# A change to a kernel

A Trainium2 kernel in raw Bass. Each change is traced through the code before it is run; then its result is given, and at the end why.

## The inputs

From the reference program:

~~~python
D_MODEL = 1024
BATCH = 1
SEQ = 512
DEPTH = 2
N_META = 16
N_EVEN = (DEPTH + 1) // 2
N_ODD = DEPTH // 2
LRU_WIDTH = D_MODEL // 2
LRU_HEADS = 4
LRU_HEAD_DIM = LRU_WIDTH // LRU_HEADS
CONV_WIDTH = 4
LRU_C = 8.0
MLA_HEADS = 8
MLA_NOPE = 64
MLA_ROPE = 32
MLA_V = 64
MLA_Q_RANK = D_MODEL // 4
MLA_KV_RANK = D_MODEL // 8
ATTN_BLOCK = 128
EVEN_IN = 2 * LRU_WIDTH + MLA_Q_RANK + MLA_KV_RANK + MLA_ROPE
EVEN_MIX = LRU_WIDTH + MLA_HEADS * MLA_V
RET_HEADS = 4
RET_QK_DIM = D_MODEL // RET_HEADS
RET_V_DIM = 2 * RET_QK_DIM
RET_CHUNK = 128
RET_IN = 2 * RET_HEADS * RET_QK_DIM + 2 * RET_HEADS * RET_V_DIM
RET_MIX = RET_HEADS * RET_V_DIM
D_FF = 4 * D_MODEL
ROPE_BASE = 10000.0
DN_ALPHA = (2 * DEPTH) ** 0.25
DN_BETA = (8 * DEPTH) ** -0.25
EPS = 1e-5
NEG_INF = -1e30
N_MIXERS = 2
N_CONV_LAYERS = (DEPTH + N_MIXERS - 1) // N_MIXERS
N_ATTN_LAYERS = DEPTH // N_MIXERS
CONV_WIDTH_2 = 3
N_HEADS = 16
KV_LATENT = 128
N_IDX_HEADS = 8
IDX_DIM = 64
TOPK_MAX = 256
def setup_inputs(seed=0):
    out = dict(first_inputs(seed))
    for name, value in second_inputs(seed + 1).items():
        if name != "x":
            out[name + "_2"] = value
    return out
def setup_inputs(seed=0):
    import zlib
    import numpy as np
    out = dict(_drawn_inputs(seed))
    spreads = {}
    factors = {'ev_b_rg_a': 8.0,
     'ev_b_rg_x': 8.0,
     'ev_q_norm_g': 8.0,
     'ev_kv_norm_g': 8.0,
     'kv_norm_g_2': 8.0,
     'kidx_ln_g_2': 8.0,
     'kidx_ln_b_2': 8.0,
     'router_bg_2': 8.0,
     'router_be_2': 7.974}
    for name, (base, spread) in spreads.items():
        noise = np.random.default_rng([zlib.crc32(name.encode()), seed]).standard_normal(out[name].shape)
        drawn = base * np.exp(spread * noise) if base else spread * noise
        out[name] = __import__('jax').numpy.asarray(drawn.astype(out[name].dtype))
    for name, factor in factors.items():
        out[name] = (out[name] * factor).astype(out[name].dtype)
    return out
~~~

## The kernel

This version passes the check below. Parts that the changes do not touch are left out, as marked.

~~~python
import math
from contextlib import ExitStack, nullcontext
import numpy as np
import concourse.bass as bass
from concourse import mybir
F = mybir.dt.float32
FR = mybir.dt.float32r
U = mybir.dt.uint32
I = mybir.dt.int32
ALU = mybir.AluOpType
ACT = mybir.ActivationFunctionType
AX = mybir.AxisListType.X
# ... lines 13 to 16 left out
SENT = -3.0e38
NSLOT = 5
# ... lines 19 to 21 left out
CAP = 64
NOV = 15
NB = 64 + NOV
NG = 4
BIG = 4096.0
# ... lines 27 to 29 left out
GROWS = ["ln1_g_2", "ln1_b_2", "ln2_g_2", "ln2_b_2"]
class Signal:
# ... lines 32 to 35 left out
    def mark(self, *keys, by=1):
        self.n += by
        for k in keys:
            self.at[k] = self.n
        return self.sem, by
    def land(self, *keys):
        return self.mark(*keys, by=16)
# ... lines 43 to 48 left out
        return key in self.at
class Rehearsal:
    def quiet(self, *a, **k):
# ... lines 52 to 58 stand in the diff
    def If(self, cond):
        return nullcontext()
class Engine:
# ... lines 62 to 66 left out
    def wait_ge(self, sem, n):
        if not self.real or self.seen.get(sem.name, 0) >= n:
            return
        assert n > 0, sem.name
        self.e.wait_ge(sem, n)
        self.seen[sem.name] = n
    def mm(self, o, l, r, start, stop):
        return self.e.matmul(o, l, r, start=start, stop=stop, skip_group_check=True)
# ... lines 75 to 82 left out
    def cp(self, o, i):
        return self.e.tensor_copy(o, i)
    def tt(self, o, a, b, op):
        return self.e.tensor_tensor(o, a, b, op)
    def ts(self, o, a, s1, s2, op0, op1=None):
        if op1 is None:
            return self.e.tensor_scalar(o, a, s1, None, op0)
        return self.e.tensor_scalar(o, a, s1, s2, op0, op1)
    def stt(self, o, a, s, b, op0, op1):
        return self.e.scalar_tensor_tensor(out=o, in0=a, scalar=s, in1=b, op0=op0, op1=op1)
# ... lines 93 to 96 left out
    def rsum(self, o, i):
        return self.e.reduce_sum(o, i, AX)
    def rmax(self, o, i):
        return self.e.reduce_max(o, i, AX)
    def scan(self, o, a, b):
        return self.e.tensor_tensor_scan(o, a, b, 0.0, ALU.mult, ALU.add)
    def dma(self, o, i):
        return self.e.dma_start(o, i)
# ... lines 105 to 111 left out
    def take(self, e, key):
        i = self.n % len(self.places)
        self.n += 1
        if self.holder[i] is not None:
            self.emptied(e, self.holder[i])
        self.holder[i] = key
        self.where[key] = self.places[i]
        return self.places[i]
    def drain(self, e):
        for i, key in enumerate(self.holder):
# ... lines 122 to 124 left out
def program(nc, A, out):
    ctx = ExitStack()
    with ctx:
# ... lines 128 to 131 left out
        ring = sb("ring", [128, NSLOT, 2048])
# ... lines 133 to 138 left out
        HX = place("hx", 8192, F, 0)
# ... lines 140 to 144 left out
        cst = sb("cst", [128, 1024])
        vrow = sb("vrow", [128, 128])
        VT = sb("VT", [128, 128])
        sm = sb("small", [128, 512])
        smu = sb("smallu", [128, 320], U)
        ps = ctx.enter_context(nc.psum_tensor("ps", [128, 4096], F))
        class Arena:
            def __init__(self, at=0):
                self.at = at
            def take(self, *dims):
                n = 1
                for d in dims:
                    n *= d
                v = AR[:, self.at:self.at + n]
                self.at += n
                assert self.at <= ARC, self.at
                if len(dims) == 2:
                    v = v.rearrange("p (a b) -> p a b", a=dims[0])
                if len(dims) == 3:
# ... lines 164 to 173 stand in the diff
            return ap.rearrange("p (a b) -> p a b", a=2)
        def split(u, T, p0=0, p1=128):
# ... lines 176 to 191 left out
        Xd = nc.dram_tensor("x_rows", (512, 1024), F, kind="Internal").ap()
        Yd = nc.dram_tensor("y_rows", (1024, 1024), F, kind="Internal").ap()
        Bd = nc.dram_tensor("bias_rows", (16, 640), F, kind="Internal").ap()
        const_in, vrow_in, x_in, rope_in, gate_in, grow_in = (
            signal(n + "_in") for n in ("const", "vrow", "x", "rope", "gate", "grow"))
        rot_in, decay_in, gb_in, bias_in, norm_in, rows_out, lut_in, lut_out, out_done = (
            signal(n) for n in ("rot_in", "decay_in", "gb_in", "bias_in", "norm_in", "rows_out", "lut_in", "lut_out",
                               "out_done"))
        slot_in = [signal(f"slot{i}_in") for i in range(NSLOT)]
        more_in = [signal(f"more{i}_in") for i in range(7)]
# ... lines 202 to 206 left out
        summed, turned, gated, normed, scored, weighed, ranked, upped, downed = (
            signal("pe_" + n) for n in
            ("summed", "turned", "gated", "normed", "scored", "weighed", "ranked", "upped", "downed"))
        act_emptied, dve_emptied = signal("act_emptied"), signal("dve_emptied")
        w_hi, w_lo, x_hi, x_lo, x_lo_pool = (signal(n) for n in ("w_hi", "w_lo", "x_hi", "x_lo", "x_lo_pool"))
        dve_init, dve_lru, dve_ln, dve_soft, dve_rot, dve_ret, dve_rows, dve_dsa, dve_route, dve_moe = (
            signal("dve_" + n) for n in
            ("init", "lru", "ln", "soft", "rot", "ret", "rows", "dsa", "route", "moe"))
        act_lru, act_ln, act_soft, act_ret, act_rows, act_dsa, act_moe = (
            signal("act_" + n) for n in ("lru", "ln", "soft", "ret", "rows", "dsa", "moe"))
        pool_lru, pool_ln, pool_rot, pool_rows, pool_moe = (
            signal("pool_" + n) for n in ("lru", "ln", "rot", "rows", "moe"))
        ov_pe, ov_act, ov_dve, ov_pool = ([signal(f"ov_{n}{l}") for l in range(2)] for n in ("pe", "act", "dve", "pool"))
# ... lines 220 to 226 left out
        U_ = {}
# ... lines 228 to 236 left out
        LOADS = []
# ... lines 238 to 275 left out
        FIRST = [len(LOADS)]
# ... lines 277 to 283 left out
        def load(e, n):
            srcs, _ = LOADS[n]
# ... lines 286 to 325 left out
        def dense(e, stage, cols, K, rhs, T, units, pair=True):
# ... lines 327 to 336 left out
            def by_lower(p, k, kn, kg, u, key):
                _, xl, _, ev = rhs(kg + k)
# ... lines 339 to 382 left out
        rb, onehot, lut = ar.take(16)[0:32], ar.take(2, 320)[0:32], ar.take(2, 320)[0:16]
        def start_sp(e):
            e.dma(cst[:, 0:768], A["c_mats"]).then_inc(*const_in.land())
            e.dma(cst[:, 768:1024], A["c_onesn"]).then_inc(*const_in.land("all"))
            X = A["x"][0]
# ... lines 388 to 411 left out
        def start_act(e):
            e.wait_ge(*dve_init["vrow"])
            r = 0
            for name, n in VROWS:
                a = A[name]
                a = a if len(a.shape) == 2 else a[0]
                if name == "ev_conv_w" or name == "conv_k_2":
                    src = a.rearrange("w (r c) -> (w r) c", c=128)
                else:
                    src = a.rearrange("l (r c) -> (l r) c", c=128)
# ... lines 422 to 435 left out
        def start_dve(e):
# ... lines 437 to 441 left out
            for f in range(8):
# ... lines 443 to 445 left out
                if f % 2 == 0:
                    e.wait_ge(*turned["x", f])
                    e.cp(hT[:, f, :], U_["x", f][:, 0:T1]).then_inc(*dve_emptied.mark(("x", f)))
                e.wait_ge(*x_hi["x", f])
                e.tt(HS[:, 1, f, :], hT[:, f, :], HS[:, 0, f, :].bitcast(F), ALU.subtract).then_inc(*x_lo.mark(("x", f)))
            e.wait_ge(*turned["vt"])
            e.cp(VT[:, :], U_["vt"][:, 0:128]).then_inc(*dve_emptied.mark("vt"))
            e.wait_ge(*summed["lut"])
            e.cp(lut, halves(U_["lut"][0:16, :])[:, :, 0:320]).then_inc(*dve_emptied.mark("lut"))
            e.wait_ge(*dve_emptied["vt"])
        def start_pool(e):
            e.wait_ge(*dve_init["eps"])
            e.wait_ge(*const_in["all"])
# ... lines 459 to 465 stand in the diff
        pR = ar.take(4, T1 + 3)
# ... lines 467 to 971 left out
        def half_x(l, hf):
            T = span(2 * l)[1]
            return lambda k: (BR[:, 0, k, 0:T], BR[:, 1, k, 0:T], x_hi["ff", l, hf, k], x_lo["ff", l, hf, k])
        def mlp_pe(e, units, l):
            for hf in range(2):
                T = span(2 * l)[1]
# ... lines 978 to 980 left out
        def mlp_act(e, l):
            T = span(2 * l)[1]
# ... lines 983 to 1000 left out
        def mlp_dve(e, l):
            T = span(2 * l)[1]
# ... lines 1003 to 1252 left out
        X = ar.take(4, 1024)
# ... lines 1254 to 1260 stand in the diff
            return bass.AP(a.tensor, off, [[0, parts], [1, n]])
        def backwards(a):
            (p, _), (_, n) = a.ap
            return bass.AP(a.tensor, a.offset + n - 1, [[p, 128], [-1, n]])
        def grid(a, *dims):
            return bass.AP(a.tensor, a.offset, [a.ap[0]] + [list(d) for d in dims])
        def rows_x(l):
            if l == 0:
                return lambda k: (HS[:, 0, k, 16:T1], HS[:, 1, k, 16:T1], x_hi["ln", 3, k], x_lo_pool["ln", 3, k])
            return lambda k: (HS[:, 0, k, 16:T1], HS[:, 1, k, 16:T1], x_hi["rows", k], x_lo["rows", k])
# ... lines 1271 to 1342 left out
        def centred(key, t):
            return act_rows["centred", key, t] if t % 2 else dve_rows["centred", key, t]
# ... lines 1345 to 1353 left out
        def factors(key, f):
            l, kind = key
# ... lines 1356 to 1368 left out
        def turn_dve(e, key, parts):
            for f in range(0, 8, 2):
                g, b = factors(key, f)
                e.wait_ge(*turned["x", key, 3, f])
                e.ts(xT(f), turn_bank(key, f), g, b, ALU.mult, ALU.add).then_inc(
                    *dve_emptied.mark(("bank", key, f // 2), ("xT", key, f)))
            if parts:
                for f in range(8):
                    e.wait_ge(*x_hi["rows", f])
                    e.tt(HS[:, 1, f, 16:T1], xT(f), HS[:, 0, f, 16:T1].bitcast(F), ALU.subtract).then_inc(
# ... lines 1379 to 1394 stand in the diff
                e.wait_ge(*ev)
            e.dma(GB[:, 0, :], spread(A[GROWS[2 * kind]], 1024 * l, 1024)).then_inc(*gb_in.land())
            e.dma(GB[:, 1, :], spread(A[GROWS[2 * kind + 1]], 1024 * l, 1024)).then_inc(*gb_in.land(key))
# ... lines 1398 to 1405 left out
        def finish_dve(e, l):
            for t in range(4):
                bn(e, t, 1)
                mean_dve(e, t, (l, 0))
# ... lines 1410 to 1417 stand in the diff
            bb = bias_row()
            e.wait_ge(*turned["turn", l, 6])
            e.dma(bb[:, 0:8], spread(A["router_bg_2"], 8 * l, 8)).then_inc(*bias_in.land())
            e.dma(bb[:, 8:72], spread(A["router_be_2"], 64 * l, 64)).then_inc(*bias_in.land(l))
            if l == 0:
                load_gb(e, (0, 0), summed[("proj", 0), 7])
            else:
                load_gb(e, (1, 0), pool_rows["x", 1, 3])
# ... lines 1426 to 1461 left out
        def conv_dve(e):
            for m in CMS:
# ... lines 1464 to 1466 left out
                if m >= 16:
# ... lines 1468 to 1477 left out
                    for j in (1, 2):
                        e.wait_ge(*dve_rows.now)
                        e.stt(v, ub[:, i, j:j + 512], vec("conv_k_2", 8 * j + f), v, ALU.mult, ALU.add).then_inc(
                            *dve_rows.mark(("conv", f)))
                if m < 8:
                    e.wait_ge(*summed["conv", m])
                    e.wait_ge(*dve_rows["conv", m])
                    e.tt(v, v, U_["conv", m][:, 0:512], ALU.mult).then_inc(*dve_emptied.mark(("conv", m)))
                    e.wait_ge(*x_hi["conv", m])
                    e.tt(YS[:, 1, m, 0:512], v, YS[:, 0, m, 0:512].bitcast(F), ALU.subtract).then_inc(
# ... lines 1488 to 1495 stand in the diff
            proj_dve(e, 0, 8)
            finish_dve(e, 0)
# ... lines 1498 to 1504 stand in the diff
        madd = ar.take(4, 512)
# ... lines 1506 to 1533 left out
        def tok_out(key, t, n):
            return U_[key, t // 2][:, 512 * (t % 2):512 * (t % 2) + n]
# ... lines 1536 to 1663 left out
        def dsa_dve(e):
# ... lines 1665 to 1696 left out
            for i in range(1, 4):
# ... lines 1698 to 1712 left out
                src = sc
                e.wait_ge(*dve_dsa["sc", i])
                for r in range(16):
# ... lines 1716 to 1719 left out
                    src = wk
# ... lines 1721 to 1752 left out
            for k in range(16):
                e.wait_ge(*x_hi["dsa", k])
                H_ = (HS, YS)[k // 8]
                e.tt(H_[:, 1, k % 8, 0:512], oT[k], H_[:, 0, k % 8, 0:512].bitcast(F), ALU.subtract).then_inc(
                    *x_lo.mark(("dsa", k)))
            proj_dve(e, 1, 16)
            finish_dve(e, 1)
        def dsa_pool(e):
            for h in range(16):
                i = h % 4
                src = bass.AP(Bd.tensor, 640 * h, [[1, 128], [1, 512]])
                e.wait_ge(*lut_out["all"])
                e.wait_ge(*dve_rows["y1", (0, 1), 3])
# ... lines 1766 to 1772 stand in the diff
            e.dma(G3[:, 128:192], spread(A["kidx_ln_g_2"], 0, 64)).then_inc(*norm_in.land())
            e.dma(G3[:, 192:256], spread(A["kidx_ln_b_2"], 0, 64)).then_inc(*norm_in.land("g"))
        ar.at = base
        xg = ar.take(NG, 512)
        xgT = ar.take(2, 4, 128)
        hs = ar.take(2, 256)
        hhT = ar.take(2, 2, CAP)
        yy = ar.take(3, 512)
        ovw = ar.take(3, 2048)
        ar.at = base
        yl = ar.take(6, 1024)
        YL = [(yl[:, 2 * t, :], yl[:, 2 * t + 1, :]) for t in range(3)] + [(HX[:, 0:1024], HX[:, 1024:2048])]
        flat = tmpA[:, :, :].rearrange("p a b -> p (a b)")
        at = [0]
        def tk(n):
            v = flat[:, at[0]:at[0] + n]
            at[0] += n
            assert at[0] <= 6 * T1
# ... lines 1791 to 1807 stand in the diff
        Yh = Yd.rearrange("a (b n) -> (a b) n", b=2)
        EW = [(A["exp_w1_2"][l], A["exp_w3_2"][l], A["exp_w2_2"][l]) for l in range(2)]
        def gate_of(l):
            return sm[:, 200 + 8 * l:208 + 8 * l]
        def over_of(l):
            return smu[:, 240 + 16 * l:256 + 16 * l].bitcast(I)
# ... lines 1814 to 1823 left out
            seq += [(0, e_), (1, e_), (2, e_ - 1)]
# ... lines 1825 to 1837 stand in the diff
        def moe_load(e, l, n):
            c, x = seq[n]
# ... lines 1840 to 1857 stand in the diff
                moe_load(e, l, n)
# ... lines 1859 to 1874 stand in the diff
            for o in range(4):
                q = e.tp(u[:, 128 * o:128 * o + 128], v[:, o, :], ident)
            return q
        def up_mm(e, units, key, xs, w1, w3):
            u = units.take(e, key)
            ends = []
            for k in range(8):
                for c, w in enumerate((w1, w3)):
                    q = e.mm(u[CAP * c:CAP * c + CAP, 512 * c:512 * c + 256],
                             xs[:, k % 4, CAP * (k // 4):CAP * (k // 4) + CAP], w[:, k, :], k == 0, k == 7)
# ... lines 1885 to 1903 left out
        def moe_pe(e, units, l):
            route_pe(e, units, l)
            for x in range(-1, 65):
# ... lines 1907 to 1911 left out
                if n < 64:
                    e.wait_ge(*xg_in[n % NG][l, n])
                    turn_rows(e, units, ("xgT", l, n), xg[:, n % NG, :]).then_inc(*turned.mark(("xgT", l, n)))
                if 0 <= x < 64:
# ... lines 1916 to 1920 left out
                    e.wait_ge(*dve_emptied["xgT", l, x])
# ... lines 1922 to 1927 stand in the diff
                    e.wait_ge(*wsignal(l, n)["moe", l, n])
# ... lines 1929 to 1934 left out
        def moe_act(e, l):
            e.wait_ge(*dve_route["x8", l])
            e.act(x8, x8, ACT.Exp).then_inc(*act_moe.mark(("x8", l)))
            e.wait_ge(*dve_route["t4", l])
            e.act(x4, t4, ACT.Exp).then_inc(*act_moe.mark(("x4", l)))
            for x in range(-1, 65):
                if x >= 1:
# ... lines 1942 to 1945 left out
                    e.acp(hhT[:, d % 2], halves(U_["hT", l, d][:, 0:2 * CAP])).then_inc(*act_emptied.mark(("hT", l, d)))
                if 0 <= x < 64:
                    e.wait_ge(*upped["w1", l, x])
                    if x >= 2:
# ... lines 1950 to 1958 stand in the diff
                    d = x - 1
                    e.wait_ge(*downed["left", l, d])
                    if d >= 3:
# ... lines 1962 to 2028 stand in the diff
                e.stt(ext, cnt, float(CAP * i), ext, ALU.is_gt, ALU.add).then_inc(*step.mark())
            e.wait_ge(*step.now)
# ... lines 2031 to 2086 stand in the diff
            e.tt(t4, t4, gs, ALU.mult).then_inc(*step.mark())
            e.wait_ge(*step.now)
            e.recip(wt[:, 0:4], t4).then_inc(*step.mark())
            e.wait_ge(*step.now)
            e.tt(wt[:, 4:8], wt[:, 0:4], x4, ALU.mult).then_inc(*step.mark(("gate", l)))
        def over_step(e, l, j):
            step = dve_moe
            if j < NOV:
                e.ts(jk, ovb, float(j), None, ALU.is_le).then_inc(*step.mark())
                e.wait_ge(*step.now)
                e.stt(jk, inc, float(j), jk, ALU.is_gt, ALU.mult).then_inc(*step.mark())
                e.wait_ge(*step.now)
                e.e.tensor_tensor_reduce(jk, jk, iota[:, 0:64], 1.0, 0.0, ALU.mult, ALU.add, oe[:, j:j + 1]).then_inc(
                    *step.mark())
                e.wait_ge(*step.now)
            elif j == NOV:
# ... lines 2103 to 2109 stand in the diff
                if n < 64:
# ... lines 2111 to 2126 stand in the diff
                    if d >= 3:
                        e.wait_ge(*yy_out[d % 3][l, d - 3])
                    e.cp(yy[CAP:2 * CAP, d % 3, :], U_["y", l, d][CAP:2 * CAP, 512:1024]).then_inc(
                        *dve_emptied.mark(("y", l, d)))
            over_run(e, l, over_dve)
            e.mset(sm[:, 242:243], 0.0).then_inc(*dve_moe.mark(("end", l)))
        def gather(e, dst, b):
            return e.e.indirect_dma_start(dst, None, Xh, bass.IndirectOffsetOnAxis(ap=ig[:, b:b + 1], axis=0),
                                          bounds_check=1023, oob_is_err=False)
# ... lines 2136 to 2145 stand in the diff
            e.wait_ge(*dve_route["ig", l])
# ... lines 2147 to 2153 stand in the diff
                    e.wait_ge(*turned["xgT", l, n])
                    gather(e, xg[:, n % NG, :], n + NG).then_inc(*xg_in[n % NG].land((l, n + NG)))
                if x >= 1:
                    d = x - 1
# ... lines 2158 to 2163 stand in the diff
            e.wait_ge(*dve_moe["over", l])
            n = e.e.value_load(over_of(l)[0:1, 15:16], min_val=0, max_val=NOV)
# ... lines 2166 to 2207 left out
        def over_act(e, l, j):
            e.wait_ge(*ov_pe[l]["w1", j])
            e.act(hs[CAP:2 * CAP, 0, :], U_["oup", l, j][0:CAP, 0:256], ACT.Silu).then_inc(*ov_act[l].mark(("silu", j)))
            e.wait_ge(*ov_pe[l]["hT", j])
            e.acp(hhT[:, 0], halves(U_["ohT", l, j][:, 0:2 * CAP])).then_inc(*ov_act[l].mark(("hT", j)))
            e.wait_ge(*ov_pe[l]["left", j])
            e.acp(yy[0:CAP, 0, :], U_["oy", l, j][0:CAP, 0:512]).then_inc(*ov_act[l].mark(("y", j)))
# ... lines 2215 to 2222 stand in the diff
            e.tt(d, d, U_["oup", l, j][CAP:2 * CAP, 512:768], ALU.mult).then_inc(*ov_dve[l].mark(("h", j)))
            e.wait_ge(*ov_pe[l]["right", j])
            e.cp(yy[CAP:2 * CAP, 0, :], U_["oy", l, j][CAP:2 * CAP, 512:1024]).then_inc(*ov_dve[l].mark(("y", j)))
            e.wait_ge(*ov_pool[l]["end", j])
        def over_pool(e, l, j):
            gather(e, xg[:, 0, :], 64 + j).then_inc(*ovx_in[l].land(j))
            e.wait_ge(*ov_act[l]["y", j])
            e.wait_ge(*ov_dve[l]["y", j])
            scatter(e, yy[:, 0, :], 64 + j).then_inc(*ovy_out[l].land(j))
# ... lines 2232 to 2369 left out
        def _(e):
            tensor(Engine(e, True))
        @block.scalar
        def _(e):
            scalar(Engine(e, True))
        @block.vector
        def _(e):
            vector(Engine(e, True))
        @block.gpsimd
        def _(e):
            pool(Engine(e, True))
        @block.sync
        def _(e):
            sync(Engine(e, True))
def constants():
    f = np.float32
    i = np.arange(128)
    mats = np.zeros((128, 768), f)
    mats[:, 0:128] = np.eye(128)
    mats[:, 128:256] = 1.0
    mats[:, 256:384] = np.where(i[None, :] > i[:, None], NEG, 0.0)
    mats[:, 384:512] = (i[:, None] < i[None, :])
    mats[:, 512:640] = i[None, :]
    for k in range(16):
        mats[80 + k, 640 + 64 + k] = -1.0
# ... lines 2395 to 2402 stand in the diff
    def angles(half):
        inv = np.power(f(10000.0), (-np.arange(half, dtype=f) / f(half)).astype(f)).astype(f)
# ... lines 2405 to 2412 left out
    lg = np.log(f(1.0) - np.power(f(2.0), (f(-5.0) - np.arange(4, dtype=f)))).astype(f)
# ... lines 2414 to 2419 left out
    onehot = (bucket[None, :] == np.arange(32)[:, None]).astype(f)
# ... lines 2421 to 2444 left out
~~~

## The check

Each version is built for the chip and then run in the instruction-level simulator with its race detector on. The run must end, and the outputs must be finite and agree with the reference within bounds. A version can fail by a data race, a semaphore race, a deadlock, NaN or inf, wrong values, a read of memory that it has not written, or a refusal by the build. The simulator fills memory that was never written with NaN and refuses most reads of bytes that still belong to an earlier tile.

## Change 1, to the kernel above

~~~diff
--- before.py
+++ after.py
@@ -52,7 +52,7 @@
         return self
     then_inc = wait_ge = matmul = transpose = activation = copy = tensor_copy = tensor_tensor = quiet
     tensor_scalar = scalar_tensor_tensor = reciprocal = memset = reduce_sum = reduce_max = dma_start = quiet
-    tensor_tensor_scan = tensor_tensor_reduce = bn_stats = bn_aggr = max = match_replace = quiet
+    tensor_tensor_scan = tensor_tensor_reduce = bn_stats = bn_aggr = max = max_index = match_replace = quiet
     indirect_dma_start = quiet
     def value_load(self, *a, **k):
         return 1
@@ -164,10 +164,9 @@
                     v = v.rearrange("p (a b c) -> p a b c", a=dims[0], b=dims[1])
                 return v
         ident, ones, tri, lstr, iota = (cst[:, i * 128:(i + 1) * 128] for i in range(5))
-        half = cst[:, 744:745]
-        slot_of = cst[:, 896:1024]
+        slot_of = cst[:, 896:960]
         rmat = cst[:, 640:736]
-        aid = cst[:, 736:744]
+        aid, empty = cst[:, 736:744], cst[:, 744:745]
         onesn = cst[:, 768:896]
         eps5, eps6 = sm[:, 0:1], sm[:, 1:2]
         def halves(ap):
@@ -459,7 +458,11 @@
             e.wait_ge(*dve_emptied["vt"])
             for i, name in enumerate(GROWS):
                 e.dma(vrow[16 * i:16 * i + 16, :], A[name].rearrange("l (r c) -> (l r) c", c=128)).then_inc(
-                    *grow_in.land("all"))
+                    *grow_in.land())
+            for l in range(2):
+                for i, name in enumerate(GROWS[0:2]):
+                    e.dma(sm[:, 384 + 16 * l + 8 * i:392 + 16 * l + 8 * i].rearrange("p (h o) -> p h o", h=2),
+                          A[name][l].rearrange("(h p o) -> p h o", h=2, o=4)).then_inc(*grow_in.land("all"))
             e.wait_ge(*dve_emptied["lut"])
             e.dma(Bd.rearrange("h (a b) -> h a b", a=2), lut).then_inc(*lut_out.land("all"))
         ar = Arena()
@@ -1254,7 +1257,7 @@
         GB = ar.take(2, 1024)
         base = ar.at
         VT2 = sm[:, 320:384]
-        r64, r8 = sm[:, 384:448], sm[:, 448:456]
+        GX = sm[:, 384:416].rearrange("p (l c) -> p l c", l=2)
         def xT(k):
             return hT[:, k, 16:T1]
         def spread(a, off, n, parts=128):
@@ -1379,16 +1382,14 @@
                         *x_lo.mark(("rows", f)))
         def turn_pool(e, key):
             e.wait_ge(*gb_in[key])
-            if key == (0, 1):
-                e.wait_ge(*x_lo["rows", 7])
+            e.wait_ge(*x_lo["rows", 7])
             for t in range(4):
                 x = X[:, t, :]
                 e.wait_ge(*turned["x", key, t, 7])
                 e.wait_ge(*centred(key, t))
                 e.tt(x, x, GB[:, 0, :], ALU.mult).then_inc(*pool_rows.mark())
                 e.wait_ge(*pool_rows.now)
-                e.tt(x, x, GB[:, 1, :], ALU.add).then_inc(*pool_rows.mark(("x",) + (KEYN[key],) + (t,)))
-        KEYN = {(0, 0): 0, (0, 1): 1, (1, 0): 2}
+                e.tt(x, x, GB[:, 1, :], ALU.add).then_inc(*pool_rows.mark(("x", 1, t)))
         def load_gb(e, key, *free):
             l, kind = key
             for ev in free:
@@ -1410,8 +1411,6 @@
             for t in range(4):
                 centre_dve(e, t, (l, 0))
             turn_dve(e, (l, 0), False)
-        def finish_pool(e, l):
-            turn_pool(e, (l, 0))
         def bias_row():
             return tmpA[:, 0, 288:360]
         def finish_sp(e, l):
@@ -1488,8 +1487,6 @@
                         *x_lo.mark(("conv", m)))
             e.wait_ge(*turned["vt2"])
             e.cp(VT2, U_["vt2"][:, 0:64]).then_inc(*dve_emptied.mark("vt2"))
-            e.ts(r64, iota[:, 0:64], -1.0, 64.0, ALU.mult, ALU.add).then_inc(*dve_rows.mark())
-            e.ts(r8, iota[:, 0:8], -1.0, 8.0, ALU.mult, ALU.add).then_inc(*dve_rows.mark())
             for t in range(4):
                 e.wait_ge(*turned["rows", t, 0])
                 e.cp(X[:, t, 0:512], U_["rows", t, 0][:, 0:512]).then_inc(*dve_emptied.mark(("rows", t, 0)))
@@ -1498,7 +1495,6 @@
         def conv_pool(e):
             e.wait_ge(*summed[("w2", 1, 1), 7])
             e.mset(ub[:, :, 0:2], 0.0).then_inc(*pool_rows.mark("pad"))
-            finish_pool(e, 0)
         ar.at = base - 2048
         oB = ar.take(8, 512)
         oT = [hT[:, k, 0:512] for k in range(8)] + [oB[:, k, :] for k in range(8)]
@@ -1766,7 +1762,6 @@
                 if h >= 4:
                     e.wait_ge(*dve_emptied["ds", 4 * (h - 4) + 3])
                 e.dma(TB[:, i, :], src).then_inc(*tb_in[i].land(h))
-            finish_pool(e, 1)
         def dsa_sp(e):
             e.wait_ge(*dve_rows["y1", (0, 1), 3])
             e.dma(G3[:, 0:128], spread(A["kv_norm_g_2"], 0, 128)).then_inc(*norm_in.land())
@@ -1791,17 +1786,15 @@
             return v
         lg = tk(4 * 72).rearrange("p (a b) -> p a b", a=4)
         bb = tk(72)
-        em, big, E_ = tk(256), tk(512), tk(512)
+        em, E_, EA, big = tk(256), tk(512), tk(512), tk(512)
         Es = tk(256).rearrange("p (a b) -> p a b", a=4)
-        cum = tk(320).rearrange("p (a b) -> p a b", a=5)
-        ext, inc, ovb, jk = tk(64), tk(64), tk(64), tk(64)
-        Pk, Bk = big[:, 0:256].rearrange("p (a b) -> p a b", a=2), em[:, 0:2 * NB].rearrange("p (a b) -> p a b", a=2)
-        g8, oh, x8 = tk(32), tk(32), tk(32)
-        m1, m2, gv, ev_, gs, t4, x4 = (tk(4) for _ in range(7))
-        eif, pos, ovk, qv = (tk(8) for _ in range(4))
-        bl = tk(8)
-        idv, idw, idx_ = tk(NB), tk(NB), tk(NB)
-        oe = tk(16)
+        cnt, ext, inc, ovb, jk = tk(64), tk(64), tk(64), tk(64), tk(64)
+        m8g, m8e, pen, x8 = (tk(32) for _ in range(4))
+        gf, t4, x4, gs = (tk(4) for _ in range(4))
+        ef, pos, ovk, qv, bl, oe = tk(8), tk(8), tk(8), tk(8), tk(8), tk(16)
+        idw = tk(64)
+        Bk = em[:, 0:128].rearrange("p (a b) -> p a b", a=8)
+        gix, eix = smu[:, 0:32], smu[:, 272:304]
         ig = smu[:, 32:32 + NB]
         isc = smu[:, 128:128 + NB]
         Xh = Xd.rearrange("a (b n) -> (a b) n", b=2)
@@ -1825,13 +1818,15 @@
         seq.append((2, 63))
         for n, what in enumerate(seq):
             ORDER[what] = n
+        def ring_slot(l, i):
+            return (FIRST[l] + (4 if i == 11 else i)) % NSLOT
         def wplace(l, n):
             i = n % 12
-            return ring[:, (FIRST[l] + i) % NSLOT] if i < NSLOT else (
-                HX[:, 2048 * (i - 5):2048 * (i - 4)] if i < 9 else ovw[:, i - 9, :])
+            return HX[:, 2048 * (i - 4):2048 * (i - 3)] if 4 <= i < 8 else (
+                ovw[:, i - 8, :] if 8 <= i < 11 else ring[:, ring_slot(l, i)])
         def wsignal(l, n):
             i = n % 12
-            return slot_in[(FIRST[l] + i) % NSLOT] if i < NSLOT else more_in[i - 5]
+            return more_in[i - 4] if 4 <= i < 11 else slot_in[ring_slot(l, i)]
         def wused(l, n):
             c, x = seq[n]
             return downed[l, x] if c == 2 else upped[l, x]
@@ -1840,18 +1835,18 @@
             W, v = EW[l][c][x], wplace(l, n)
             if n >= 12:
                 e.wait_ge(*wused(l, n - 12))
-            elif n < NSLOT:
-                kind, key = LOADS[FIRST[l] - NSLOT + n][1]
+            elif 4 <= n < 11:
+                e.wait_ge(*summed[("proj", l), 7])
+            else:
+                kind, key = LOADS[FIRST[l] - NSLOT + min(n, 4)][1]
                 e.wait_ge(*(w_lo[key] if kind == "lo" else summed[key]))
-            else:
-                e.wait_ge(*summed[("proj", l), 7])
             if c == 2:
                 src, dst = W.rearrange("(p o) n -> p o n", o=2), v.rearrange("p (o n) -> p o n", o=2)
             else:
                 src, dst = W.rearrange("(h p o) n -> p h (o n)", h=2, o=4), v.rearrange("p (h n) -> p h n", h=2)
             e.dma(dst, src).then_inc(*wsignal(l, n).land(("moe", l, n)))
         for i in range(NSLOT):
-            n = max(k for k in range(192) if k % 12 == i)
+            n = max(k for k in range(192) if k % 12 == (11 if i == 4 else i))
             before_load[FIRST[0] + i] = lambda n=n: [wused(0, n)]
         def moe_sp(e, l):
             for n in range(192):
@@ -1859,16 +1854,21 @@
         def route_pe(e, units, l):
             tok_pe(e, units, ("r", (l, 0)), 72, ("router", l))
             u = units.take(e, ("cum", l))
-            e.wait_ge(*dve_route["es", l])
-            for t in range(5):
-                o = u[:, 64 * t:64 * t + 64]
-                for i in range(min(t + 1, 4)):
-                    q = e.mm(o, lstr if i == t else ones, Es[:, i, :], i == 0, i == min(t, 3))
+            for i in range(4):
+                e.wait_ge(*dve_route["es", l, i])
+                e.mm(u[:, 64 * i:64 * i + 64], lstr, Es[:, i, :], i == 0, i == 3)
+                q = e.mm(u[:, 64 * i + 64:320].rearrange("p (a b) -> p a b", a=4 - i), ones,
+                         grid(Es[:, i, :], (0, 4 - i), (1, 64)), False, i == 3)
             q.then_inc(*ranked.mark(("cum", l)))
             u = units.take(e, ("idx", l))
+            e.wait_ge(*dve_route["onehot", l])
+            q = index_mm(e, u, 64, EA.rearrange("p (a b) -> p a b", a=8))
+            q.then_inc(*ranked.mark(("idx", l)))
+        def index_mm(e, u, n, rows):
             for c in range(8):
-                e.wait_ge(*dve_route["onehot", l, c])
-                e.mm(u[:, 0:NB], Pk[:, c % 2, :], Bk[:, c % 2, :], c == 0, c == 7).then_inc(*ranked.mark(("idx", l, c)))
+                for p in (0, CAP):
+                    q = e.mm(u[p:p + CAP, 0:n], big[:, 64 * c:64 * c + 64], rows[:, c, :], c == 0, c == 7)
+            return q
         def turn_rows(e, units, key, src):
             v = src.rearrange("s (p o) -> s o p", o=4)
             u = units.take(e, key)
@@ -1922,6 +1922,10 @@
                     a, b = up_mm(e, units, ("up", l, x), xgT[:, x % 2], *w)
                     a.then_inc(*upped.mark(("w1", l, x)))
                     b.then_inc(*upped.mark((l, x)))
+                if x == 3:
+                    u = units.take(e, ("more idx", l))
+                    e.wait_ge(*dve_route["more onehot", l])
+                    index_mm(e, u, 16, Bk).then_inc(*ranked.mark(("more idx", l)))
                 if x >= 1:
                     d = x - 1
                     n = ORDER[2, d]
@@ -1950,9 +1954,8 @@
                         e.wait_ge(*turned["hT", l, x - 2])
                     e.act(hs[CAP:2 * CAP, x % 2, :], U_["up", l, x][0:CAP, 0:256], ACT.Silu).then_inc(
                         *act_emptied.mark(("up", l, x)))
-                if x == 2:
+                if x == 16:
                     for t in range(4):
-                        e.wait_ge(*rows_out[l])
                         e.wait_ge(*pool_rows["x", 2 * l, 3])
                         e.act(X[:, t, :], X[:, t, :], ACT.Identity, scale=ALPHA).then_inc(*act_moe.mark(("alpha", l)))
                 if x >= 1:
@@ -1962,67 +1965,67 @@
                         e.wait_ge(*yy_out[d % 3][l, d - 3])
                     e.acp(yy[0:CAP, d % 3, :], U_["y", l, d][0:CAP, 0:512]).then_inc(*act_emptied.mark(("y", l, d)))
             over_run(e, l, over_act)
+        def rows_of(e, u, a, b, key):
+            e.ts(idw[:, 0:b - a], u, -1024.0, -1024.0, ALU.is_ge, ALU.mult).then_inc(*dve_route.mark())
+            e.wait_ge(*dve_route.now)
+            e.stt(ig[:, a:b], u, empty, idw[:, 0:b - a], ALU.add, ALU.add).then_inc(*dve_route.mark(key))
+            return e.ts(isc[:, a:b], u, empty, None, ALU.add)
         def route_dve(e, l):
+            step = dve_route
+            key = ("r", (l, 0))
+            i8, i64 = iota[:, 0:8], iota[:, 0:64]
+            def eight(v, t):
+                return v[:, 8 * t:8 * t + 8]
+            e.wait_ge(*bias_in[l])
+            for t in range(4):
+                G, et = lg[:, t, 0:8], em[:, 64 * t:64 * t + 64]
+                e.wait_ge(*summed[key, t])
+                e.tt(lg[:, t, :], tok_out(key, t, 72), bb, ALU.add).then_inc(*dve_emptied.mark((key, t // 2)))
+                e.wait_ge(*dve_emptied.now)
+                e.e.max(eight(m8g, t), G).then_inc(*step.mark())
+                e.wait_ge(*step.now)
+                e.e.max_index(eight(gix, t), eight(m8g, t), G).then_inc(*step.mark())
+                e.wait_ge(*step.now)
+                e.cp(gf[:, t:t + 1], gix[:, 8 * t:8 * t + 1]).then_inc(*step.mark())
+                e.wait_ge(*step.now)
+                e.ts(eight(pen, t), i8, gf[:, t:t + 1], SENT, ALU.not_equal, ALU.mult).then_inc(*step.mark())
+                e.wait_ge(*step.now)
+                e.tt(grid(et, (8, 8), (1, 8)), grid(lg[:, t, 8:72], (8, 8), (1, 8)), grid(eight(pen, t), (1, 8), (0, 8)),
+                     ALU.add).then_inc(*step.mark())
+                e.wait_ge(*step.now)
+                e.e.max(eight(m8e, t), et).then_inc(*step.mark())
+                e.wait_ge(*step.now)
+                e.e.max_index(eight(eix, t), eight(m8e, t), et).then_inc(*step.mark())
+                e.wait_ge(*step.now)
+                e.cp(ef[:, 2 * t:2 * t + 2], eix[:, 8 * t:8 * t + 2]).then_inc(*step.mark())
+                e.wait_ge(*step.now)
+                first = E_[:, 64 * t:64 * t + 64]
+                e.ts(first, i64, ef[:, 2 * t:2 * t + 1], None, ALU.is_equal).then_inc(*step.mark())
+                e.wait_ge(*step.now)
+                e.stt(Es[:, t, :], i64, ef[:, 2 * t + 1:2 * t + 2], first, ALU.is_equal, ALU.add).then_inc(
+                    *step.mark(("es", l, t)))
+            e.wait_ge(*step.now)
+            c64 = [(64, 8), (1, 64)]
+            e.tt(E_[:, 256:512], Es.rearrange("p a b -> p (a b)"), E_[:, 0:256], ALU.subtract).then_inc(*step.mark())
+            e.wait_ge(*step.now)
+            e.tt(grid(EA, *c64), grid(E_, *c64), grid(aid, (1, 8), (0, 64)), ALU.mult).then_inc(*step.mark())
+            e.wait_ge(*ranked["cum", l])
+            e.tt(grid(big, (256, 2), (1, 256)), grid(E_, (256, 2), (1, 256)), grid(U_["cum", l], (0, 2), (1, 256)),
+                 ALU.mult).then_inc(*step.mark())
+            e.wait_ge(*step.now)
+            e.rsum(pos, grid(big, *c64)).then_inc(*step.mark())
+            e.wait_ge(*step.now)
+            e.tt(grid(big, *c64), grid(slot_of, (0, 8), (1, 64)), grid(pos, (1, 8), (0, 64)), ALU.is_equal).then_inc(
+                *step.mark(("onehot", l)))
+            e.cp(cnt, U_["cum", l][:, 256:320]).then_inc(*dve_emptied.mark(("cum", l)))
+            e.tt(grid(x8, (8, 4), (1, 8)), lg[:, :, 0:8], grid(m8g, (8, 4), (0, 8)), ALU.subtract).then_inc(
+                *step.mark(("x8", l)))
+            e.tt(t4, grid(m8e[:, 1:2], (8, 4)), grid(m8e, (8, 4)), ALU.subtract).then_inc(*step.mark(("t4", l)))
+            e.wait_ge(*ranked["idx", l])
+            rows_of(e, U_["idx", l][:, 0:64], 0, 64, ("ig", l)).then_inc(*dve_emptied.mark(("idx", l)))
+        def more_index_dve(e, l):
             wt = gate_of(l)
             step = dve_route
-            def v48(a):
-                return grid(a, (8, 4), (1, 8))
-            def v464(a):
-                return grid(a, (64, 4), (1, 64))
-            def v864(a):
-                return grid(a, (64, 8), (1, 64))
-            def each(a, n):
-                return grid(a, (1, 4), (0, n))
-            r8b, r64b = grid(r8, (0, 4), (1, 8)), grid(r64, (0, 4), (1, 64))
-            G = lg[:, :, 0:8]
-            key = ("r", (l, 0))
-            for t in range(4):
-                e.wait_ge(*summed[key, t])
-                e.wait_ge(*bias_in[l])
-                e.tt(lg[:, t, :], tok_out(key, t, 72), bb, ALU.add).then_inc(*dve_emptied.mark((key, t // 2)))
-            e.wait_ge(*dve_emptied.now)
-            e.rmax(m1, G).then_inc(*step.mark())
-            e.wait_ge(*step.now)
-            e.tt(v48(x8), G, each(m1, 8), ALU.subtract).then_inc(*step.mark(("x8", l)))
-            e.tt(v48(g8), G, each(m1, 8), ALU.is_equal).then_inc(*step.mark())
-            e.wait_ge(*step.now)
-            e.tt(v48(g8), v48(g8), r8b, ALU.mult).then_inc(*step.mark())
-            e.wait_ge(*step.now)
-            e.rmax(gv, v48(g8)).then_inc(*step.mark())
-            e.wait_ge(*step.now)
-            e.tt(v48(oh), r8b, each(gv, 8), ALU.is_equal).then_inc(*step.mark())
-            e.wait_ge(*step.now)
-            e.ts(g8, oh, -SENT, SENT, ALU.mult, ALU.add).then_inc(*step.mark())
-            e88 = grid(em, (64, 4), (8, 8), (1, 8))
-            e.tt(e88, grid(lg[:, 0, 8:16], (72, 4), (8, 8), (1, 8)), grid(oh, (8, 4), (1, 8), (0, 8)), ALU.mult).then_inc(
-                *step.mark())
-            e.wait_ge(*step.now)
-            e.tt(e88, e88, grid(g8, (8, 4), (1, 8), (0, 8)), ALU.add).then_inc(*step.mark())
-            e.wait_ge(*step.now)
-            for k, mk in enumerate((m1, m2)):
-                ek_ = E_[:, 256 * k:256 * k + 256]
-                e.rmax(mk, v464(em)).then_inc(*step.mark())
-                e.wait_ge(*step.now)
-                e.tt(v464(big), v464(em), each(mk, 64), ALU.is_equal).then_inc(*step.mark())
-                e.wait_ge(*step.now)
-                e.tt(v464(big), v464(big), r64b, ALU.mult).then_inc(*step.mark())
-                e.wait_ge(*step.now)
-                e.rmax(ev_, v464(big)).then_inc(*step.mark())
-                e.wait_ge(*step.now)
-                e.tt(v464(ek_), r64b, each(ev_, 64), ALU.is_equal).then_inc(*step.mark())
-                e.ts(eif[:, 4 * k:4 * k + 4], ev_, -1.0, 64.0, ALU.mult, ALU.add).then_inc(*step.mark())
-                e.wait_ge(*step.now)
-                if k == 0:
-                    e.stt(em, ek_, SENT, em, ALU.mult, ALU.add).then_inc(*step.mark())
-                    e.wait_ge(*step.now)
-            e.tt(t4, m2, m1, ALU.subtract).then_inc(*step.mark(("t4", l)))
-            e.wait_ge(*act_moe["x8", l])
-            e.rsum(gs, v48(x8)).then_inc(*step.mark(("gs", l)))
-            e.tt(v464(Es[:, 0, :]), v464(E_[:, 0:256]), v464(E_[:, 256:512]), ALU.add).then_inc(*step.mark(("es", l)))
-            e.wait_ge(*ranked["cum", l])
-            e.cp(cum, U_["cum", l][:, 0:320].rearrange("p (a b) -> p a b", a=5)).then_inc(*dve_emptied.mark(("cum", l)))
-            e.wait_ge(*dve_emptied["cum", l])
-            cnt = cum[:, 4, :]
             e.ts(ext, cnt, float(CAP), None, ALU.is_gt).then_inc(*step.mark())
             for i in range(2, 512 // CAP):
                 e.wait_ge(*step.now)
@@ -2031,56 +2034,33 @@
             e.scan(inc, ones[:, 0:64], ext).then_inc(*step.mark())
             e.wait_ge(*step.now)
             e.tt(ovb, inc, ext, ALU.subtract).then_inc(*step.mark(("ovb", l)))
-            for k in range(2):
-                o = 256 * k
-                e.tt(v464(big[:, o:o + 256]), v464(E_[:, o:o + 256]), v464(cum[:, 0, :]), ALU.mult).then_inc(*step.mark())
             e.wait_ge(*step.now)
-            e.rsum(pos, v864(big)).then_inc(*step.mark())
+            c64 = [(64, 8), (1, 64)]
+            e.tt(grid(big, *c64), grid(E_, *c64), grid(ovb, (0, 8), (1, 64)), ALU.mult).then_inc(*step.mark())
             e.wait_ge(*step.now)
-            e.tt(v864(big), v864(E_), grid(ovb, (0, 8), (1, 64)), ALU.mult).then_inc(*step.mark())
-            e.wait_ge(*step.now)
-            e.rsum(ovk, v864(big)).then_inc(*step.mark())
-            e.wait_ge(*step.now)
+            e.rsum(ovk, grid(big, *c64)).then_inc(*step.mark())
             e.ts(qv, pos, float(CAP), None, ALU.is_ge).then_inc(*step.mark())
             for i in range(2, 512 // CAP):
                 e.wait_ge(*step.now)
                 e.stt(qv, pos, float(CAP * i), qv, ALU.is_ge, ALU.add).then_inc(*step.mark())
             e.wait_ge(*step.now)
             e.stt(pos, qv, -float(CAP), pos, ALU.mult, ALU.add).then_inc(*step.mark())
-            e.wait_ge(*step.now)
-            e.stt(bl, ovk, 63.0, qv, ALU.add, ALU.add).then_inc(*step.mark())
-            e.wait_ge(*step.now)
-            e.tt(bl, bl, eif, ALU.subtract).then_inc(*step.mark())
-            e.wait_ge(*step.now)
+            e.tt(bl, ovk, qv, ALU.add).then_inc(*step.mark())
             e.ts(qv, qv, 1.0, None, ALU.min).then_inc(*step.mark())
             e.wait_ge(*step.now)
             e.tt(bl, bl, qv, ALU.mult).then_inc(*step.mark())
             e.wait_ge(*step.now)
-            e.tt(bl, bl, eif, ALU.add).then_inc(*step.mark(("bl", l)))
+            e.ts(bl, bl, -1.0, None, ALU.add).then_inc(*step.mark())
             e.wait_ge(*step.now)
-            for c in range(8):
-                if c >= 2:
-                    e.wait_ge(*ranked["idx", l, c - 2])
-                e.ts(Pk[:, c % 2, :], slot_of, pos[:, c:c + 1], None, ALU.is_equal).then_inc(*step.mark())
-                e.ts(Bk[:, c % 2, :], iota[:, 0:NB], bl[:, c:c + 1], aid[:, c:c + 1], ALU.is_equal, ALU.mult).then_inc(
-                    *step.mark(("onehot", l, c)))
-            e.wait_ge(*ranked["idx", l, 7])
-            e.cp(idv, U_["idx", l][:, 0:NB]).then_inc(*dve_emptied.mark(("idx", l)))
-            e.wait_ge(*dve_emptied["idx", l])
-            e.ts(idw, idv, 0.0, BIG + 1.0, ALU.is_equal, ALU.mult).then_inc(*step.mark())
+            b16 = [(16, 8), (1, 16)]
+            e.tt(grid(em, *b16), grid(iota, (0, 8), (1, 16)), grid(bl, (1, 8), (0, 16)), ALU.is_equal).then_inc(
+                *step.mark())
             e.wait_ge(*step.now)
-            e.stt(idv, idv, -1.0, idw, ALU.add, ALU.add).then_inc(*step.mark())
-            e.wait_ge(*step.now)
-            e.ts(idx_, idv, 512.0, -512.0, ALU.is_ge, ALU.mult).then_inc(*step.mark())
-            e.wait_ge(*step.now)
-            e.tt(idx_, idx_, idv, ALU.add).then_inc(*step.mark())
-            e.wait_ge(*step.now)
-            e.ts(idx_, idx_, 2.0, half, ALU.mult, ALU.add).then_inc(*step.mark())
-            e.wait_ge(*step.now)
-            e.cp(ig, idx_).then_inc(*step.mark(("ig", l)))
-            e.ts(idw, idv, 2.0, half, ALU.mult, ALU.add).then_inc(*step.mark())
-            e.wait_ge(*step.now)
-            e.cp(isc, idw).then_inc(*step.mark(("isc", l)))
+            e.tt(grid(em, *b16), grid(em, *b16), grid(aid, (1, 8), (0, 16)), ALU.mult).then_inc(*step.mark())
+            e.tt(grid(big, *c64), grid(slot_of, (0, 8), (1, 64)), grid(pos, (1, 8), (0, 64)), ALU.is_equal).then_inc(
+                *step.mark(("more onehot", l)))
+            e.wait_ge(*act_moe["x8", l])
+            e.rsum(gs, grid(x8, (8, 4), (1, 8))).then_inc(*step.mark())
             e.wait_ge(*act_moe["x4", l])
             e.ts(t4, x4, 1.0, None, ALU.add).then_inc(*step.mark())
             e.wait_ge(*step.now)
@@ -2103,7 +2083,15 @@
                 e.cp(oe[:, 15:16], inc[:, 63:64]).then_inc(*step.mark())
                 e.wait_ge(*step.now)
                 e.cp(over_of(l), oe).then_inc(*step.mark(("over", l)))
+        def columns_dve(e, l, step, dst, src):
+            dst, src = (v.rearrange("p o (h s) -> p o h s", h=2) for v in (
+                dst, src[:, 0:512].rearrange("p (o n) -> p o n", o=4)))
+            g, b = (grid(GX[:, l, 8 * i:8 * i + 8], (1, 4), (4, 2), (0, CAP)) for i in range(2))
+            e.tt(dst, src, g, ALU.mult).then_inc(*step.mark())
+            e.wait_ge(*step.now)
+            return e.tt(dst, dst, b, ALU.add)
         def moe_dve(e, l):
+            e.wait_ge(*grow_in["all"])
             route_dve(e, l)
             for x in range(-1, 65):
                 n = x + 1
@@ -2111,16 +2099,21 @@
                     e.wait_ge(*turned["xgT", l, n])
                     if n >= 2:
                         e.wait_ge(*upped[l, n - 2])
-                    e.cp(xgT[:, n % 2], U_["xgT", l, n][:, 0:512].rearrange("p (a b) -> p a b", a=4)).then_inc(
-                        *dve_emptied.mark(("xgT", l, n)))
+                    columns_dve(e, l, dve_moe, xgT[:, n % 2], U_["xgT", l, n]).then_inc(*dve_emptied.mark(("xgT", l, n)))
                 if 0 <= x < 64:
                     d = hs[CAP:2 * CAP, x % 2, :]
                     e.wait_ge(*act_emptied["up", l, x])
                     e.wait_ge(*upped[l, x])
                     e.tt(d, d, U_["up", l, x][CAP:2 * CAP, 512:768], ALU.mult).then_inc(
                         *dve_moe.mark(("h", l, x)))
-                if x >= 3:
-                    over_step(e, l, x - 3)
+                if x == 2:
+                    more_index_dve(e, l)
+                if x == 3:
+                    e.wait_ge(*ranked["more idx", l])
+                    rows_of(e, U_["more idx", l][:, 0:NB - 64], 64, NB, ("more ig", l)).then_inc(
+                        *dve_emptied.mark(("more idx", l)))
+                if x >= 8:
+                    over_step(e, l, x - 8)
                 if x >= 1:
                     d = x - 1
                     e.wait_ge(*downed[l, d])
@@ -2136,10 +2129,18 @@
         def scatter(e, src, b):
             return e.e.indirect_dma_start(Yh, bass.IndirectOffsetOnAxis(ap=isc[:, b:b + 1], axis=0), src, None,
                                           bounds_check=2047, oob_is_err=False)
+        def rows_pool(e, l, t):
+            x = X[:, t, :]
+            e.wait_ge(*rows_out[l])
+            e.wait_ge(*gb_in[l, 0])
+            e.wait_ge(*turned["x", (l, 0), t, 7])
+            e.tt(x, x, GB[:, 0, :], ALU.mult).then_inc(*pool_rows.mark())
+            e.wait_ge(*pool_rows.now)
+            e.tt(x, x, GB[:, 1, :], ALU.add).then_inc(*pool_rows.mark(("x", 2 * l, t)))
         def moe_pool(e, l):
             for t in range(4):
-                e.wait_ge(*pool_rows["x", 2 * l, t])
-            e.dma(Xd.rearrange("(t p) n -> p t n", p=128), X[:, :, :]).then_inc(*rows_out.land(l))
+                e.wait_ge(*centred((l, 0), t))
+                e.dma(Xd[128 * t:128 * t + 128, :], X[:, t, :]).then_inc(*rows_out.land(l))
             e.wait_ge(*summed[("r", (l, 0)), 3])
             e.mset(xg[:, :, :], 0.0).then_inc(*pool_moe.mark())
             e.wait_ge(*pool_moe.now)
@@ -2147,7 +2148,7 @@
             e.wait_ge(*rows_out[l])
             for b in range(NG):
                 gather(e, xg[:, b, :], b).then_inc(*xg_in[b].land((l, b)))
-            e.wait_ge(*dve_route["isc", l])
+            e.wait_ge(*dve_emptied["idx", l])
             for x in range(-1, 65):
                 n = x + 1
                 if n + NG < 64 and n < 64:
@@ -2158,6 +2159,9 @@
                     e.wait_ge(*act_emptied["y", l, d])
                     e.wait_ge(*dve_emptied["y", l, d])
                     scatter(e, yy[:, d % 3, :], d).then_inc(*yy_out[d % 3].land((l, d)))
+                if x in (4, 7, 10, 13):
+                    rows_pool(e, l, (x - 4) // 3)
+            e.wait_ge(*dve_emptied["more idx", l])
             over_run(e, l, over_pool)
             e.mset(sm[:, 241:242], 0.0).then_inc(*pool_moe.mark(("end", l)))
         def over_run(e, l, block):
@@ -2215,8 +2219,7 @@
             e.wait_ge(*ov_pool[l]["end", j])
         def over_dve(e, l, j):
             e.wait_ge(*ov_pe[l]["xgT", j])
-            e.cp(xgT[:, 0], U_["oxT", l, j][:, 0:512].rearrange("p (a b) -> p a b", a=4)).then_inc(
-                *ov_dve[l].mark(("xgT", j)))
+            columns_dve(e, l, ov_dve[l], xgT[:, 0], U_["oxT", l, j]).then_inc(*ov_dve[l].mark(("xgT", j)))
             d = hs[CAP:2 * CAP, 0, :]
             e.wait_ge(*ov_act[l]["silu", j])
             e.wait_ge(*ov_pe[l]["w3", j])
@@ -2395,8 +2398,8 @@
         mats[64 + k, 640 + 80 + k] = 1.0
     for k in range(2):
         for t in range(4):
-            mats[:, 736 + 4 * k + t] = 512 * k + 128 * t + i + 1
-    mats[:, 744] = i >= CAP
+            mats[:, 736 + 4 * k + t] = 2 * (512 * k + 128 * t + i) - 2048
+    mats[:, 744] = 2048 + (i >= CAP)
     onesn = np.full((128, 256), 1.0 / 1024, f)
     p = i % CAP
     onesn[:, 128:256] = (8 * (p % 4 + 4 * (p // 32)) + p // 4 % 8)[None, :]
~~~

### Trace

1. Hunks in order.
   - `max_index` joins the rehearsal names.
   - `slot_of` shrinks to 64 columns; `half` becomes `empty`.
   - `start_pool` adds four DMAs into `sm` 384:416, on `grow_in`.
   - `r64, r8` become `GX`.
   - `turn_pool` always waits `x_lo["rows",7]` and marks `("x",1,t)`. `finish_pool`, its two calls, and the r64/r8 writes go.
   - The scratch in `tmpA` and `smu` is laid out anew.
   - Weight places change: i=4..7 HX, 8..10 `ovw`, 11 and 0..3 ring.
   - `route_pe` streams `cum`; `index_mm` writes two 64-row halves; PE at x=3 takes a `"more idx"` unit.
   - ACT's alpha scaling moves from x=2 to x=16.
   - `route_dve` uses max/max_index; `more_index_dve` runs at x=2, `rows_of` twice, `over_step` from x=8.
   - `columns_dve` applies gain and bias after the transpose.
   - The pool stores centred rows and runs `rows_pool` at x=4,7,10,13.
   - The constants `aid` and column 744 change.

2. GX. The source `"(h p o) -> p h o"` gives feature 512h+4p+o at column 4h+o. `turn_rows` uses `"s (p o) -> s o p"`, so PSUM partition p, column 128o+64h+s, holds that same feature. The grid `(1,4),(4,2),(0,CAP)` reads column o+4h, which matches. The base 384+16l+8i equals `GX[:, l, 8i:8i+8]`. `moe_dve` waits `grow_in["all"]`, now eight DMAs or 128. All are waited at the total, so partial DMA counts cannot satisfy the wait. Whether an unseen early stage writes `sm` 384:416 is in left-out lines.

3. Scratch size: 288+72+256+512·3=2152; Es 2408; five 64s 2728; four 32s 2856; four 4s 2872; five 8s and 16 give 2928; `idw` 2992. The limit is 6·T1 with T1=528, or 3168. `bb` still starts at 288, where `bias_row()` puts it. In `smu`, gix is 0:32, ig 32:111, isc 128:207, over 240:272, eix 272:304; these are disjoint.

4. Weights. n=0..3 use ring slots FIRST+0..3; n=11 uses FIRST+4 and waits LOADS[FIRST-5+4], the last load of that same slot. n=4..7 take HX 0..8192 and n=8..10 take `ovw` 0..2, all after `summed[("proj", l),7]`. `more_in[i-4]` spans 0..6 and seven exist. For n≥12 the period is still 12 and `wused(l, n-12)` guards the same place. The load after layer 0 into slot FIRST+4 waits for n=191, which is `(2,63)`, so `downed[0,63]`. No slot has two users.

5. `cum` matmuls, all in one bank (320 columns). i=0: `lstr` to 0:64 with start clears the bank's bits; `ones` to 64:320 without start finds clear bits and overwrites. i=1: `lstr` adds on 64:128, `ones` on 128:320. i=3: `lstr` on 192:256, `ones` on 256:320. Column block t is lstr·Es_t plus ones·Es_i for i<t, and the last block is the total. Could the missing stop on 0:64 matter? The Trainium skill's PSUM page says `last_mm` has no observable effect, and `mm` passes `skip_group_check=True`.

6. Routing. `max` over 8 values and `max_index` give the group. `pen` is 0 for it and SENT elsewhere; logit+SENT stays finite. The top eight of `et` are the group's eight, so columns 0 and 1 of `eix` are the two experts. Each step waits `step.now` before a dependent read. `x8` and `t4` read column 0 and columns 1, 0 of each eight, as the softmax needs.

7. Index values. `aid` is 2(512k+tok)-2048, from -2048 to -2; column 4k+t matches E_'s order. isc = u+2048+half gives 2(512k+tok)+half; an empty slot gives 2048 or 2049, over bound 2047. ig subtracts 1024 when u≥-1024: k=1, tok=0 gives u=-1024 and row 0; k=0 keeps 2tok; empty gives 1024 or 1025, over 1023. `stt` has one PSUM tensor input. `slot_of` for p 0..63 is a permutation of 0..63. Halves 0 and 64 in `index_mm` start in different quadrants, so both start flags are safe.

8. Overflow: bl=(ovk+qv)·min(qv,1)-1, which is -1 for no overflow and otherwise block ovb+qv-1. `Bk` is 16 wide and 15 columns are read. `big` is rewritten at x=2 after `ranked["idx", l]`. `ts(qv, qv, 1.0, None, ALU.min)` follows two readers of qv with no wait. This is a write after reads on the vector queue, which the skill's PSUM page calls strict FIFO; the read-after-write hazard of the vector page is not this case. A race detector stricter than that remains possible.

9. Reads that cross semaphores. `cnt` is marked on `dve_emptied` and read at x=2 with no wait on it; in between DVE waits for later `dve_route` increments, so the copy is complete. The pool reads ig 64:79 after `dve_emptied["more idx"]`, which belongs to the isc instruction behind the ig one. Again in-order completion of one engine carries it, the assumption every cumulative Signal marked by an engine's compute instructions rests on.

10. Units, four places of two banks. x=3: hT2 D, xgT4 A, up3 B, more idx C, y2 D; x=4: hT3 A, xgT5 B, up4 C. y2 needs hT2 emptied, done at the head of ACT x=3; hT3 needs xgT4 emptied, done at the head of DVE x=3. up4 needs `more idx` emptied, after DVE's h3; that needs PE's `index_mm`, which needs `more onehot` from DVE x=2. No cycle. xgT5 writes only bank 0 of B, while DVE's read of up3 is in bank 1, so even an ACT-only guard leaves no conflict.

11. X rows. The pool stores after `centred((l, 0), t)`. `rows_pool` waits `rows_out[l]` (all four DMAs), `gb_in[l, 0]` and `turned`, then marks `("x",2l,t)`. ACT at x=16 waits `("x",2l,3)`, marked at pool x=13, whose work does not need ACT past x=13. The sync queue's `load_gb` for (0,1) is in left-out lines; if it stood before `moe_sp` and waited `("x",0,3)` it would hang, but nothing printed shows that. GB lies below `base`, so the expert buffers do not cover it.

12. `columns_dve` in place: multiply, wait, add. Three free dimensions match the removed `e88` form. In the overflow block it adds an `ov_dve` mark that its own wait covers. Slots never gathered hold zeros and become the bias, then scatter out of bounds and are dropped.

13. Weighing: no printed line yields a certain fault. The riskiest new access is ig 64:79 and `"more idx"`, closed by `e.wait_ge(*dve_emptied["more idx", l])` with in-order completion. Residual risks are a race report on qv, a clash on `sm` 384:416, or the unseen GB load. The forecast is a pass.

Verdict before the run: it passes the check (chance of passing: 71 in 100).

### Result

The version passed the check. It also gave the right result on a Trainium2 chip.

## Why change 1 passed

A near version deadlocked:

~~~text
DeadlockException: Deadlock detected!
simulate(): machine quiescent with 41 timeline(s) still parked — deadlock:
  core 0 I-10603: parked on SemWait { wait: SyncWait { sync_type: semaphore, id: 158, ant_name: Some("s_dve_emptied"), wait_mode: sem_ge_imm, wait_value: Some(277), wait_reg: None }, receive_overhead_ns: 29 }
  core 0 I-19607: parked on SemWait { wait: SyncWait { sync_type: semaphore, id: 155, ant_name: Some("s_pe_upped"), wait_mode: sem_ge_imm, wait_value: Some(9), wait_reg: None }, receive_overhead_ns: 8 }
[cut]
~~~

From that version to this one:

~~~diff
--- before.py
+++ after.py
@@ -2084,10 +2084,10 @@
                 e.wait_ge(*step.now)
                 e.cp(over_of(l), oe).then_inc(*step.mark(("over", l)))
-        def columns_dve(e, l, dst, src):
+        def columns_dve(e, l, step, dst, src):
             dst, src = (v.rearrange("p o (h s) -> p o h s", h=2) for v in (
                 dst, src[:, 0:512].rearrange("p (o n) -> p o n", o=4)))
             g, b = (grid(GX[:, l, 8 * i:8 * i + 8], (1, 4), (4, 2), (0, CAP)) for i in range(2))
-            e.tt(dst, src, g, ALU.mult).then_inc(*dve_moe.mark())
-            e.wait_ge(*dve_moe.now)
+            e.tt(dst, src, g, ALU.mult).then_inc(*step.mark())
+            e.wait_ge(*step.now)
             return e.tt(dst, dst, b, ALU.add)
         def moe_dve(e, l):
@@ -2100,5 +2100,5 @@
                     if n >= 2:
                         e.wait_ge(*upped[l, n - 2])
-                    columns_dve(e, l, xgT[:, n % 2], U_["xgT", l, n]).then_inc(*dve_emptied.mark(("xgT", l, n)))
+                    columns_dve(e, l, dve_moe, xgT[:, n % 2], U_["xgT", l, n]).then_inc(*dve_emptied.mark(("xgT", l, n)))
                 if 0 <= x < 64:
                     d = hs[CAP:2 * CAP, x % 2, :]
@@ -2109,5 +2109,5 @@
                 if x == 2:
                     more_index_dve(e, l)
-                if x == 4:
+                if x == 3:
                     e.wait_ge(*ranked["more idx", l])
                     rows_of(e, U_["more idx", l][:, 0:NB - 64], 64, NB, ("more ig", l)).then_inc(
@@ -2220,5 +2220,5 @@
         def over_dve(e, l, j):
             e.wait_ge(*ov_pe[l]["xgT", j])
-            columns_dve(e, l, xgT[:, 0], U_["oxT", l, j]).then_inc(*ov_dve[l].mark(("xgT", j)))
+            columns_dve(e, l, ov_dve[l], xgT[:, 0], U_["oxT", l, j]).then_inc(*ov_dve[l].mark(("xgT", j)))
             d = hs[CAP:2 * CAP, 0, :]
             e.wait_ge(*ov_act[l]["silu", j])
~~~

The easiest place to break is the PSUM unit that PE takes for `("more idx", l)` at x == 3. `units.take` makes PE wait until the old holder of a place is emptied, and the trace's count of four places puts `up` of x = 4 on that unit. DVE must therefore empty it before DVE itself needs `up` of x = 4. The passing code does so: under `if x == 3:`, after the `h` multiply of x = 3, `rows_of` reads the unit and marks `("more idx", l)`. That needs only `index_mm`, fed by `more_index_dve` at x == 2.

The near version read it under `if x == 4:`, behind `e.wait_ge(*act_emptied["up", l, x])` and `e.wait_ge(*upped[l, x])` for x = 4. PE then waits for DVE, DVE for ACT or PE, and ACT for PE. The message fits: `upped` gets two marks per expert, so 9 is `("w1", 0, 4)`, which ACT awaits before its Silu. The instruction parked on `s_dve_emptied` 277 is likely PE's `up` matmul of x = 4; the message does not name it.

The `step` argument of `columns_dve` also differs. It keeps `dve_moe` out of the conditional overflow block, but a stall at layer 0's fifth expert comes before that block, so no run here shows what it prevents.

The trace in hindsight. Step 10 decided it: it placed `up4` behind `more idx` and found the release after h3, the very order that the near version broke. Its four places of two banks, and where `hT` is taken, rest on left-out lines; the message's 9 agrees. Step 12 is false in part: "Slots never gathered hold zeros" is true only for the first `NG` = 4 experts, because `xg` is cleared once per layer. Later, a skipped row keeps what an earlier expert gathered; it is finite, and its scatter is still dropped. The pass settles the doubts of step 8 about `qv`, of step 2 about `sm` 384:416, and of step 11 about the `GB` load. Step 12 said of the overflow marks only that their own wait covers them; it did not say why `dve_moe` would be wrong there.

To carry over. When a new user of a rotating PSUM unit is added, check that the reader empties it in its own program order before it waits on work that the producer can issue only after reusing that unit.
